# A change to a kernel

A Trainium2 kernel in Tile for eight cores. Each change is traced through the code before it is run; then its result is given, and at the end why.

## The inputs

From the reference program:

~~~python
D_MODEL = 1024
BATCH = 1
SEQ = 512
DEPTH = 2
MEM_LEN = 256
RET_HEADS = 4
RET_DK = 64
RET_DV = 128
RET_CHUNK = 256
MOBA_HEADS = 4
MOBA_DH = 64
MOBA_BLOCK = 256
MOBA_TOPK = 3
MOBA_QCHUNK = 32
MEM_HEADS = 4
MEM_DH = 64
N_GROUPS = 4
EXPERTS_PER_GROUP = 4
N_EXPERTS = N_GROUPS * EXPERTS_PER_GROUP
TOPK_IN_GROUP = 2
EXPERT_FF = 512
EPS = 1e-6
PAD_MULT = 256
RET_QK = RET_HEADS * RET_DK
RET_V = RET_HEADS * RET_DV
MOBA_W = MOBA_HEADS * MOBA_DH
MEM_W = MEM_HEADS * MEM_DH
D_MIX = RET_V + MOBA_W + MEM_W
IN_SPLITS = [RET_QK, RET_QK, RET_V, RET_V, MOBA_W, MOBA_W, MOBA_W, MEM_W]
D_IN = sum(IN_SPLITS)
SPLIT_POINTS = [int(v) for v in np.cumsum(IN_SPLITS)[:-1]]
kernel_name = "hymba_retention_moba_memory_hmoe"
_drawn_inputs = setup_float32
def setup_float32(seed: int = 0) -> dict:
    key = jax.random.key(0)
    ks = jax.random.split(key, 24)
    f32 = jnp.float32
    def nrm(k, shape, fan_in):
        return jax.random.normal(k, shape, f32) * (fan_in ** -0.5)
    def gain(k, shape):
        return 1.0 + 0.02 * jax.random.normal(k, shape, f32)
    return {
        "x": jax.random.normal(ks[0], (BATCH, SEQ, D_MODEL), f32),
        "mem": jax.random.normal(ks[1], (BATCH, MEM_LEN, D_MODEL), f32),
        "norm1_g": gain(ks[2], (DEPTH, D_MODEL)),
        "w_in": nrm(ks[3], (DEPTH, D_MODEL, D_IN), D_MODEL),
        "ret_norm_g": gain(ks[4], (DEPTH, RET_HEADS, RET_DV)),
        "moba_qn_g": gain(ks[5], (DEPTH, MOBA_DH)),
        "moba_kn_g": gain(ks[6], (DEPTH, MOBA_DH)),
        "mem_norm_g": gain(ks[7], (DEPTH, D_MODEL)),
        "w_mem_kv": nrm(ks[8], (DEPTH, D_MODEL, 2 * MEM_W), D_MODEL),
        "mem_qn_g": gain(ks[9], (DEPTH, MEM_DH)),
        "mem_kn_g": gain(ks[10], (DEPTH, MEM_DH)),
        "w_out": nrm(ks[11], (DEPTH, D_MIX, D_MODEL), D_MIX),
        "norm2_g": gain(ks[12], (DEPTH, D_MODEL)),
        "w_router_grp": nrm(ks[13], (DEPTH, D_MODEL, N_GROUPS), D_MODEL),
        "b_router_grp": 0.01 * jax.random.normal(ks[14], (DEPTH, N_GROUPS), f32),
        "w_router_exp": nrm(ks[15], (DEPTH, D_MODEL, N_EXPERTS), D_MODEL),
        "b_router_exp": 0.01 * jax.random.normal(ks[16], (DEPTH, N_EXPERTS), f32),
        "w_exp_gate": nrm(ks[17], (DEPTH, N_EXPERTS, D_MODEL, EXPERT_FF), D_MODEL),
        "w_exp_up": nrm(ks[18], (DEPTH, N_EXPERTS, D_MODEL, EXPERT_FF), D_MODEL),
        "w_exp_down": nrm(ks[19], (DEPTH, N_EXPERTS, EXPERT_FF, D_MODEL), EXPERT_FF),
    }
def setup_float32(seed=0):
    import zlib
    import numpy as np
    out = dict(_drawn_inputs(seed))
    spreads = {}
    factors = {'moba_qn_g': 4.79,
     'moba_kn_g': 4.806,
     'mem_norm_g': 5.296,
     'mem_qn_g': 7.809,
     'mem_kn_g': 8.0,
     'b_router_exp': 3.018,
     'ret_norm_g': 2.91}
    for name, (base, spread) in spreads.items():
        noise = np.random.default_rng([zlib.crc32(name.encode()), seed]).standard_normal(out[name].shape)
        drawn = base * np.exp(spread * noise) if base else spread * noise
        out[name] = __import__('jax').numpy.asarray(drawn.astype(out[name].dtype))
    for name, factor in factors.items():
        out[name] = (out[name] * factor).astype(out[name].dtype)
    return out
def setup_inputs():
    return {k: jnp.asarray(v).astype(jnp.bfloat16) for k, v in setup_float32(0).items()}
~~~

## The kernel

This version passes the check below. Parts that the changes do not touch are left out, as marked.

~~~python
import numpy as np
import ml_dtypes
import concourse.bass as bass
from concourse import mybir
BF = mybir.dt.bfloat16
F16 = mybir.dt.float16
F32 = mybir.dt.float32
I32 = mybir.dt.int32
A = mybir.AluOpType
AF = mybir.ActivationFunctionType
AX = mybir.AxisListType
G8 = [list(range(8))]
EPS = 1e-6
C = 96
ROUNDS = -(-512 // C)
def input_shard_spec():
    ex = (None, ("core_a", "core_b", "hbm"), None, None)
    return {
        "w_out": (None, None, "hbm"),
        "w_router_grp": (None, "hbm", None),
        "w_router_exp": (None, "hbm", None),
        "w_exp_gate": ex,
        "w_exp_up": ex,
        "w_exp_down": ex,
    }
# ... lines 26 to 53 left out
def kernel(tc, ins, outs):
    nc = tc.nc
    V, S, T, P, SY = nc.vector, nc.scalar, nc.tensor, nc.gpsimd, nc.sync
# ... lines 57 to 70 left out
    def ps(dt=F32):
        if over[0]:
            return pd.tile([128, 512 if dt == F32 else 1024], dt, tag="pd", name="pdt")
        return pp.tile([128, 512 if dt == F32 else 1024], dt, tag="ps", name="pst")
    TAGS = {"hT0": "bigA", "hT1": "bigA", "xa0": "bigA", "xa1": "bigA", "fa": "bigA", "yx0": "bigA", "yx1": "bigA",
# ... lines 76 to 78 left out
            "xgT0": "xgT", "xgT1": "xgT", "ksq": "m3", "kn": "m10",
            "sqj": "sqj", "sqj2": "m13", "PT": "m8", "hth0": "m12", "hth1": "m13", "tg": "m7",
            "Pm": "m2"}
    BUFS = {"bigA": 2, "xres": 2}
    def sb(shape, dt, name, pool=None, **k):
        if pool is None and name in TAGS:
            k["tag"] = TAGS[name]
            if k["tag"] in BUFS and BUFS[k["tag"]] > 1:
                k["bufs"] = BUFS[k["tag"]]
        return (pool or ap_).tile(shape, dt, name=name, **k)
    def dep(later, earlier, sync=True):
        tc.add_manual_dep(later.ins, earlier.ins.name,
                          mybir.DependencyInfo(mybir.DependencyClass.Sync if sync else mybir.DependencyClass.NoSync,
                                               mybir.DependencyReason.DATA), reason="order")
    cid = sb([128, 128], BF, "cid", cp)
    S.dma_start(out=cid[:], in_=dr["cb"][:, 0, :])
    vrow = sb([8, 128], BF, "vrow", cp)
    S.dma_start(out=vrow[:], in_=ins["norm1_g"][0].rearrange("(k p) -> k p", p=128))
# ... lines 97 to 101 left out
    S.dma_start(out=vrow3[:], in_=ins["mem_norm_g"][:, :].rearrange("l (k p) -> (l k) p", p=128))
# ... lines 103 to 118 left out
    COLS = ((0, 64, hd * 64 + q4 * 1536), (64, 64, hd * 64 + q4 * 1536 + 256),
            (128, 64, hd * 128 + q4 * 1792 - hq * 64 + 512), (192, 64, hd * 128 + q4 * 1472 - hq * 64 + 576),
            (256, 128, hd * 128 + 1024))
    def load_win(l, part=range(5), gate=None):
        wv = ins["w_in"][l].rearrange("(k p) n -> p k n", p=128)
        for a in part:
            c0, n, off = COLS[a]
            off = nc.s_assert_within(SY.snap(off), 0, 2560 - n, skip_runtime_bounds_check_because="pid < 8 bounds every column offset")
            d = SY.dma_start(out=wi[l][:, :, c0:c0 + n], in_=wv[:, :, bass.ds(off, n)])
            if gate is not None:
                dep(d, gate)
    load_win(0, range(4))
    wm = [sb([128, 8, 128], BF, f"wm{l}", wp) for l in range(2)]
    def load_wm(l):
        v = ins["w_mem_kv"][l].rearrange("(k p) n -> p k n", p=128)
        SY.dma_start(out=wm[l][:, :, 0:64], in_=v[:, :, bass.ds(hd * 64, 64)])
        SY.dma_start(out=wm[l][:, :, 64:128], in_=v[:, :, bass.ds(hd * 64 + 256, 64)])
# ... lines 136 to 160 left out
    def load_wout(l, gate=None):
        w = ins["w_out"][l]
        for d in (SY.dma_start(out=wo[l][:, 0:4, :], in_=w[0:512, :].rearrange("(k p) n -> p k n", p=128)),
                  SY.dma_start(out=wo[l][0:64, 4:8, :], in_=w[512:768, :].rearrange("(k p) n -> p k n", p=64)),
                  SY.dma_start(out=wo[l][64:128, 4:8, :], in_=w[768:1024, :].rearrange("(k p) n -> p k n", p=64))):
            if gate is not None:
                dep(d, gate)
    def load_moe(l, part, gate=None, half=None):
        e, kind = part
        t, n = {"g": (wg, "w_exp_gate"), "u": (wu, "w_exp_up"), "d": (wd, "w_exp_down")}[kind]
        ks = slice(0, t[l].shape[2]) if half is None else slice(4 * half, 4 * half + 4)
        d = SY.dma_start(out=t[l][:, e, ks], in_=ins[n][l, e].rearrange("(k p) n -> p k n", p=128)[:, ks])
        if gate is not None:
            dep(d, gate)
    load_wout(0)
    def load_router(l):
        SY.dma_start(out=wr[l][:, :, 0:4], in_=ins["w_router_grp"][l].rearrange("(k p) n -> p k n", p=128))
        SY.dma_start(out=wr[l][:, :, 4:20], in_=ins["w_router_exp"][l].rearrange("(k p) n -> p k n", p=128))
        SY.dma_start(out=bb[l][:, 0:4], in_=ins["b_router_grp"][l:l + 1, :].to_broadcast([128, 4]))
        SY.dma_start(out=bb[l][:, 4:20], in_=ins["b_router_exp"][l:l + 1, :].to_broadcast([128, 16]))
# ... lines 181 to 196 left out
    def warm(n, lhs=None, p=None):
        p = ps() if p is None else p
        m = None
        for _ in range(n):
            m = T.matmul(p[:], lhsT=(ones_16[:] if lhs is None else lhs), rhs=wrm[:], start=True, stop=True)
        return m
# ... lines 203 to 212 left out
    def rcol_from(ss, n, name):
        sd = sb([128, n], F32, name + "_sd")
        S.activation(sd[:], ss, AF.Sqrt, bias=eps[:], scale=1.0 / 1024)
        r = sb([128, n], F32, name)
        V.reciprocal(r[:], sd[:])
        return r
    def newton_steps(out, t, a, iters):
        r = [lambda: V.tensor_scalar(out=a.bitcast(I32), in0=t.bitcast(I32), scalar1=1, scalar2=None, op0=A.arith_shift_right),
             lambda: V.tensor_scalar(out=out.bitcast(I32), in0=a.bitcast(I32), scalar1=-1, scalar2=0x5F3759DF, op0=A.mult, op1=A.add)]
        for _ in range(iters):
            r += [lambda: V.tensor_tensor(out=a, in0=out, in1=out, op=A.mult),
                  lambda: V.scalar_tensor_tensor(out=a, in0=a, scalar=-0.5, in1=t, op0=A.mult, op1=A.mult),
                  lambda: V.scalar_tensor_tensor(out=out, in0=a, scalar=1.5, in1=out, op0=A.add, op1=A.mult)]
        return r
    def newton(out, t, a, iters):
        for f in newton_steps(out, t, a, iters):
            f()
    def weave(*lists):
        lists = [list(x) for x in lists]
        while any(lists):
            for x in lists:
                if x:
                    x.pop(0)()
    hT0 = sb([128, 4, 2, 4, 128], F16, "hT0")
    ss0 = sb([128, 4], F32, "ss0")
    sqj = sb([128, 1024], BF, "sqj")
    sqj2 = sb([128, 1024], BF, "sqj2")
    S.activation(sqj[:], x_sb[:, 0, :], AF.Square, accum_out=ss0[:, 0:1])
    for c in range(2):
        for k2 in range(4):
# ... lines 243 to 247 left out
            for a in range(2):
# ... lines 249 to 253 left out
                else:
                    eva = S.activation(dst, src, AF.Copy, scale=vec[:, k:k + 1])
        if c == 0:
            warm(3)
    sq3 = V.tensor_tensor_reduce(out=sqj2[:], in0=x_sb[:, 3, :], in1=x_sb[:, 3, :], scale=1.0, scalar=0.0,
                                 op0=A.mult, op1=A.add, accum_out=ss0[:, 3:4])
    dep(sq3, evl, False)
    for i in (1, 2):
        sqa = S.activation(sqj[:], x_sb[:, i, :], AF.Square, accum_out=ss0[:, i:i + 1])
        dep(sqa, eva, False)
    rc0 = sb([128, 4], F32, "rc0")
# ... lines 265 to 269 left out
    def eps0():
        V.tensor_scalar(out=ev0[:], in0=ss0[:], scalar1=EPS / 1024, scalar2=EPS * EPS, op0=A.mult, op1=A.add)
# ... lines 272 to 278 left out
    V.tensor_scalar(out=vec2[:, 16:18], in0=vec2[:, 16:18], scalar1=0.5, scalar2=None, op0=A.mult)
# ... lines 280 to 297 left out
        def rest():
            (P if l else V).tensor_tensor(out=whi[:, :, 64:128], in0=wm[l][:, :, 64:128], in1=gb, op=A.mult)
# ... lines 300 to 316 left out
    def mem_sq_v(junk):
        V.tensor_tensor_reduce(out=junk, in0=mem_sb[:, 0, :], in1=mem_sb[:, 0, :], scale=1.0, scalar=0.0, op0=A.mult, op1=A.add,
                               accum_out=ssm[:, 0:1])
    def mem_sq():
        S.activation(sqj[:], mem_sb[:, 1, :], AF.Square, accum_out=ssm[:, 1:2])
        nt = sb([128, 2], F32, "nwt2")
        na = sb([128, 2], F32, "nwa2")
        return [lambda: V.tensor_scalar(out=nt[:], in0=ssm[:], scalar1=1.0 / 1024, scalar2=EPS, op0=A.mult, op1=A.add),
                lambda: V.tensor_scalar(out=evm[:], in0=nt[:], scalar1=EPS, scalar2=None, op0=A.mult)
                ] + newton_steps(rcm[:], nt[:], na[:], 2)
    def mem_kv_mm(l):
        pk = ps()
        for i in range(2):
            for k in range(8):
                mt = memT[:, k, i * 128:(i + 1) * 128]
                T.matmul(pk[:, i * 128:(i + 1) * 128], lhsT=mt, rhs=whl[l][:, k, 0:128], start=(k == 0), stop=False)
                T.matmul(pk[:, i * 128:i * 128 + 64], lhsT=mt, rhs=whl[l][:, k, 128:192], start=False, stop=(k == 7))
        return pk[:, 0:256].rearrange("p (i c) -> p i c", i=2)
    def mem_kv_fin(l, pkv, kvs=None):
# ... lines 336 to 343 left out
        for i in range(2):
            S.activation(ksq[:, i, :], pkv[:, i, 0:64], AF.Square, accum_out=sk[:, i:i + 1])
        if kvs is not None:
            S.copy(kvs[:], pkv)
            pkv = kvs
        P.memset(vm[:, :, 64:66], 1.0)
        def vals_():
            for i in range(2):
                S.activation(vm[:, i, 0:64], pkv[:, i, 64:128], AF.Copy, scale=rcm[:, i:i + 1])
        ch = [lambda: V.scalar_tensor_tensor(out=gkm[:, l, :], in0=gkb[:, l, 0, :], scalar=0.125, in1=gkb[:, l, 1, :], op0=A.mult, op1=A.mult),
              lambda: V.scalar_tensor_tensor(out=nt[:], in0=sk[:], scalar=1.0 / 64, in1=evm[:], op0=A.mult, op1=A.add)]
        ch += newton_steps(rk[:], nt[:], na[:], 2)
        def mul(dst, i):
            return lambda: V.scalar_tensor_tensor(out=dst[:, i], in0=pkv[:, i, 0:64], scalar=rk[:, i:i + 1], in1=gkm[:, l, :],
                                                  op0=A.mult, op1=A.mult)
# ... lines 359 to 362 left out
    def mem_kT(hl2, act=None):
        pt = ps(F16)
        for i in range(2):
            T.transpose(pt[:, i * 128:(i + 1) * 128], hl2[:, i].rearrange("p a b -> p (a b)"), ident16)
        kt = sb([128, 256], F16, "kT2", tag="kT2")
        (V.tensor_copy if act is None else S.copy)(kt[:], pt[:, 0:256])
        return kt
    kvs = sb([128, 2, 128], F32, "kvs", cp)
    x_own = xo_bf
    def hk(hT, k):
        return hT[:, :, k // 4, k % 4, :]
    def hl(hT, k, i):
        return hT[:, i, k // 4, k % 4, :]
    KA, KB = (0, 1, 4, 5), (2, 3, 6, 7)
    def dup(y, lo, hi):
        return y[lo:hi, :, 0, :], y[lo:hi, :, 1, :]
    def f4(a):
        return a.rearrange("p (j t) -> p j t", j=4)
    def bc3(r, n):
        return r.unsqueeze(2).to_broadcast([r.shape[0], r.shape[1], n])
    def finish(yt, y, gain):
        for h in range(2):
# ... lines 385 to 394 left out
            else:
                S.activation(d, src, AF.Copy, scale=1.0 if gain is None else gain)
    def mix_ret(l, hT, rc, y):
        w = wi[l]
# ... lines 399 to 404 left out
        V.tensor_scalar(out=rh[:], in0=rc[:], scalar1=0.5, scalar2=None, op0=A.mult)
        r2 = sb([128, 4], F32, "rsq", tag="rsq")
        V.tensor_tensor(out=r2[:], in0=rc[:], in1=rc[:], op=A.mult)
        pqk = ps()
        def vg(c0, ks=range(8), p=None):
            if p is None:
                p = pd.tile([128, 512], F32, tag="pd", name="pdt")
            for i in range(4):
                for k in ks:
                    T.matmul(p[:, i * 128:(i + 1) * 128], lhsT=hl(hT, k, i), rhs=w[:, k, c0:c0 + 128], start=(k == 0 and i == 0),
                             stop=(k == 7 and i == 3))
            return p
        def qk(ks):
            for k in ks:
                T.matmul(pqk[:], lhsT=w[:, k, 0:128], rhs=hk(hT, k), start=(k == 0), stop=(k == 7))
# ... lines 420 to 439 left out
        V.tensor_tensor(out=m1[:], in0=qkr[:], in1=rot[:, 0, :], op=A.mult)
        m2 = sb([128, 512], F16, "m2t", tag="m3")
        V.tensor_tensor(out=m2[:], in0=prt[:], in1=rot[:, 1, :], op=A.mult)
        V.tensor_tensor(out=kT[:], in0=m1[64:128, :], in1=m2[64:128, :], op=A.add)
        V.tensor_tensor(out=qT[:], in0=m1[0:64, :], in1=m2[0:64, :], op=A.add)
        for g in range(4):
            S.activation(v[:, g, :], pvv[:, g * 128:(g + 1) * 128], AF.Copy, scale=rc[:, g:g + 1])
        pgg = vg(256)
        for g in range(4):
            S.activation(th[:, g, :], pgg[:, g * 128:(g + 1) * 128], AF.Tanh, scale=rh[:, g:g + 1])
        pt = sb([128, 4, 512], F16, "ptd", tag="m7")
        for kb in range(4):
# ... lines 452 to 458 left out
        for i in range(4):
            for kb in range(i + 1):
                T.matmul(po[:, i * 128:(i + 1) * 128], lhsT=pt[:, kb, (i - kb) * 128:(i - kb + 1) * 128], rhs=v[:, kb, :],
                         start=(kb == 0), stop=(kb == i))
            S.activation(osq[:], po[:, i * 128:(i + 1) * 128], AF.Square, accum_out=so[:, i:i + 1])
        V.scalar_tensor_tensor(out=sg[:], in0=th[:], scalar=1.0, in1=f4(pgg[:]), op0=A.add, op1=A.mult)
        t1 = sb([128, 4, 128], F32, "t1", tag="m13")
        t1_ = V.tensor_tensor(out=t1[:], in0=f4(po[:]), in1=sg[:], op=A.mult)
        V.tensor_tensor(out=so[:], in0=so[:], in1=r2[:], op=A.mult)
# ... lines 468 to 471 left out
        sd = sb([128, 4], F32, "sd", tag="sd")
        S.activation(sd[:], so[:], AF.Sqrt, bias=eps[:], scale=1.0 / 128)
        V.reciprocal(sd[:], sd[:])
        V.tensor_tensor(out=sd[:], in0=sd[:], in1=r2[:], op=A.mult)
# ... lines 476 to 480 left out
    def mix_soft(l, hT, rc, ev, y):
# ... lines 482 to 505 left out
        def proj(c, ks=range(8)):
            if len(pj) == c:
                p = pd.tile([128, 512], F32, tag="pd", name="pdt")
                pj.append(p[:].rearrange("p (i s) -> p i s", i=2))
            for i in range(2):
                for k in ks:
                    T.matmul(pj[c][:, i, :], lhsT=hl(hT, k, 2 * c + i), rhs=w[:, k, 0:256], start=(k == 0 and i == 0), stop=(k == 7 and i == 1))
        def raw(c):
            cs = slice(2 * c, 2 * c + 2)
            p = pj[c]
            q_ = S.activation(sqs[:, cs, :], p[:, :, 0:192], AF.Square)
            S.copy(nr[:, cs, 0, :], p[:, :, 0:64])
            S.copy(nr[:, cs, 1:3, :], p[:, :, 128:192].unsqueeze(2).to_broadcast([128, 2, 2, 64]))
            return q_
        def norms(c):
            cs = slice(2 * c, 2 * c + 2)
            return [lambda: V.tensor_reduce(out=nt[:, cs, :], in_=sqs[:, cs, :].rearrange("p i (h d) -> p i h d", h=3), axis=AX.X, op=A.add),
                    lambda: V.scalar_tensor_tensor(out=nt[:, cs, :], in0=nt[:, cs, :], scalar=1.0 / 64, in1=bc3(ev[:, cs], 3),
                                                   op0=A.mult, op1=A.add)
                    ] + newton_steps(fac[:, cs, :], nt[:, cs, :], na[:, cs, :], 2) + [
                lambda: V.tensor_tensor(out=nr[:, cs, 3, :], in0=pj[c][:, :, 64:128], in1=bc3(fac[:, cs, 1], 64), op=A.mult)]
        def vals(c):
            for i in range(2):
                g = 2 * c + i
                S.activation(va[:, g, 0:64], pj[c][:, i, 192:256], AF.Copy, scale=rc[:, g:g + 1])
        def qTr(c):
            p1 = ps(F16)
            for i in range(2):
                T.transpose(p1[0:64, i * 128:(i + 1) * 128], nr[:, 2 * c + i, 0, :], ident16)
            S.copy(qT[:, 256 * c:256 * c + 256], p1[0:64, 0:256])
        def cqT(c):
            p1 = ps(F16)
            for i in range(2):
                T.transpose(p1[:, i * 128:(i + 1) * 128], nr[:, 2 * c + i, 1:3, :].rearrange("p a b -> p (a b)"), ident16)
            S.copy(cq[:, 256 * c:256 * c + 256], p1[:, 0:256])
        def kTr(c):
            p1 = pd.tile([128, 1024], F16, tag="pd", name="pdt") if l else ps(F16)
            for i in range(2):
                T.transpose(p1[0:64, i * 128:(i + 1) * 128], nr[:, 2 * c + i, 3, :], ident16)
            S.activation(kT[:, 256 * c:256 * c + 256], p1[0:64, 0:256], AF.Copy, scale=vk[0:64, l:l + 1])
        def mem_mm(h, n=0):
            p = ps()
            warm(n, p=p)
            for a in range(2):
                i = 2 * h + a
                T.matmul(p[:, a * 256:(a + 1) * 256], lhsT=cq[:, i * 128:(i + 1) * 128], rhs=kT2[:], start=True, stop=True)
            rs = slice(2 * h, 2 * h + 2)
            def exps():
                for a in range(2):
                    i = 2 * h + a
                    S.activation(pM[:, 2 * i:2 * i + 2, :].rearrange("p a b -> p (a b)"), p[:, a * 256:(a + 1) * 256], AF.Exp,
                                 bias=nb[:, i, 1:2], scale=fac[:, i, 2:3])
            return [lambda: V.tensor_reduce(out=mx[:, rs, 1], in_=p[:].rearrange("p (a m) -> p a m", a=2), axis=AX.X, op=A.max),
                    lambda: V.scalar_tensor_tensor(out=nb[:, rs, 1], in0=mx[:, rs, 1], scalar=-1.0, in1=fac[:, rs, 2],
                                                   op0=A.mult, op1=A.mult)], exps
        def moba_mm(i, nw=0):
            n = (i + 1) * 128
            b0 = i * (i + 1) // 2
            p = ps()
            warm(nw, p=p)
            T.matmul(p[:, 0:n], lhsT=qT[:, i * 128:n], rhs=kT[:, 0:n], start=True, stop=False)
            T.matmul(p[:, i * 128:n], lhsT=identb, rhs=mS, start=False, stop=True)
            def exps():
                S.activation(pS[:, b0:b0 + i + 1, :].rearrange("p a b -> p (a b)"), p[:, 0:n], AF.Exp, bias=nb[:, i, 0:1],
                             scale=fac[:, i, 0:1])
            return [lambda: V.tensor_reduce(out=mx[:, i, 0:1], in_=p[:, 0:n], axis=AX.X, op=A.max),
                    lambda: V.scalar_tensor_tensor(out=nb[:, i, 0:1], in0=mx[:, i, 0:1], scalar=-1.0, in1=fac[:, i, 0:1],
                                                   op0=A.mult, op1=A.mult)], exps
        def mobaT(lo, hi):
            p = ps(F16)
            for b in range(lo, hi):
                T.transpose(p[:, (b - lo) * 128:(b - lo + 1) * 128], pS[:, b, :], ident16)
            V.tensor_copy(tS[:, lo:hi, :].rearrange("p a b -> p (a b)"), p[:, 0:(hi - lo) * 128])
        def memTr(h):
            p = ps(F16)
            for b in range(4):
                T.transpose(p[:, b * 128:(b + 1) * 128], pM[:, 4 * h + b, :], ident16)
            d = tM[:, 4 * h:4 * h + 4, :].rearrange("p a b -> p (a b)")
            V.tensor_copy(d, p[:, 0:512])
        def mobaPV():
            po = ps()
            for i in range(4):
                for kb in range(i + 1):
                    T.matmul(po[:, i * 66:(i + 1) * 66], lhsT=tS[:, i * (i + 1) // 2 + kb, :], rhs=va[:, kb, :], start=(kb == 0), stop=(kb == i))
            pov = po[:, 0:264].rearrange("p (i s) -> p i s", i=4)
            def scale_():
                V.reciprocal(den[:, :, 0], pov[:, :, 64])
                V.tensor_tensor(out=yt[:, :, 0:64], in0=pov[:, :, 0:64], in1=bc3(den[:, :, 0], 64), op=A.mult)
            return scale_
        def memPV():
            pom = ps()
            for i in range(4):
                for kb in range(2):
                    T.matmul(pom[:, i * 66:(i + 1) * 66], lhsT=tM[:, 2 * i + kb, :], rhs=vm[:, kb, :], start=(kb == 0), stop=(kb == 1))
            pov = pom[:, 0:264].rearrange("p (i s) -> p i s", i=4)
            def scale_():
                V.reciprocal(den[:, :, 1], pov[:, :, 64])
                V.tensor_tensor(out=yt[:, :, 64:128], in0=pov[:, :, 0:64], in1=bc3(den[:, :, 1], 64), op=A.mult)
            return scale_
        if l:
            for c in range(2):
                proj(c, KA)
            proj(0, KB)
        else:
            proj(0)
        raw(0)
        if l:
            proj(1, KB)
            raw(1)
            cqT(0)
            qTr(0)
            warm(2)
            cqT(1)
            qTr(1)
            vals(0)
            vals(1)
            r0, x0 = mem_mm(0)
            r1, x1 = mem_mm(1)
            n0, n1 = norms(0), norms(1)
            weave(n0[0:3])
            weave(n0[3:-1], n1[0:6])
            weave(n0[-1:])
            weave(n1[6:-1], r0)
            weave(n1[-1:], r1)
            warm(2)
            kTr(0)
            x0()
            ra, xa_ = moba_mm(0, 2)
            rb, xb_ = moba_mm(1)
            kTr(1)
            x1()
            r2_, x2 = moba_mm(2)
            r3, x3 = moba_mm(3)
            weave(ra, rb)
            xa_()
            xb_()
            weave(r2_)
            x2()
            weave(r3)
            x3()
            memTr(0)
            memTr(1)
            mobaT(0, 6)
            sc_ = memPV()
            mobaT(6, 10)
            sc_()
            mobaPV()()
            warm(2)
            finish(yt, y, None)
            warm(7)
        else:
            mem_sq_v(pM[:].rearrange("p a b -> p (a b)").bitcast(BF))
            eps0()
            wv = mem_w(0)
            ev_ = mem_T()
            mn = mem_sq()
            n0, n1 = norms(0), norms(1)
            weave(n0[0:1])
            wv()
            weave(ev_)
            proj(1)
            raw(1)
            pkv = mem_kv_mm(0)
            hl2, vm, ch, vm_ = mem_kv_fin(0, pkv, kvs)
            qTr(0)
            cqT(0)
            weave(n0[1:5], rcs[0:4], mn[0:2])
            weave(n0[5:-1], mn[2:6], rcs[4:8])
            weave(n0[-1:], n1[0:1])
            warm(1)
            kTr(0)
            weave(ch[0:5], n1[1:5], mn[6:], rcs[8:])
            qTr(1)
            cqT(1)
            weave(ch[5:10], n1[5:-1])
            vals(0)
            vals(1)
            vm_()
            ra, xa_ = moba_mm(0)
            rb, xb_ = moba_mm(1)
            weave(n1[-1:] + [ra[0], ch[10], ch[11], rb[0], ch[12], ra[1], ch[13], rb[1]])
            warm(3)
            kTr(1)
            r2_, x2 = moba_mm(2)
            r3, x3 = moba_mm(3)
            xa_()
            xb_()
            kT2 = mem_kT(hl2, True)
            r0, x0 = mem_mm(0)
            r1, x1 = mem_mm(1)
            weave(r2_)
            x2()
            weave(r3)
            mem_w(1)()
            x3()
            weave(r0)
            x0()
            weave(r1)
            x1()
            mobaT(0, 6)
            mobaT(6, 10)
            memTr(0)
            sc_ = mobaPV()
            memTr(1)
            sc_()
            warm(2)
            memPV()()
            warm(3)
            finish(yt, y, None)
            warm(5)
    rc, ev, hT = rc0, ev0, hT0
    for l in range(2):
        y = sb([128, 4, 2, 128], F16, f"y{l}")
        with tc.If(pid < 4) as cmp:
            mix_ret(l, hT, rc, y)
        with cmp.Else():
            with tc.manual_schedule(engines={mybir.EngineType.PE, mybir.EngineType.Activation, mybir.EngineType.DVE, mybir.EngineType.Pool}):
                mix_soft(l, hT, rc, ev, y)
        yr = sb([128, 8, 128], F16, f"yr{l}")
        with tc.collective(replica_groups=G8, shared_outs=[yr[:]], sems=1) as cc:
            inc = cc.remote_dma_broadcast_einops(yr[:], y[:].rearrange("p j b t -> p (j b) t"), remote_sem=cc.sems[0],
                                                 rearrange="R p S t -> S p R t")
            if l == 0:
                pv4 = ps(BF)
                T.transpose(pv4[:, 0:24], vrow4[:, :], identb[0:24, 0:24])
                V.tensor_copy(vec4[:], pv4[:, 0:24])
            warm(4 if l else 3)
            cc.wait_inc(cc.sems[0], inc, acquire=[yr[:]])
        yo32 = sb([128, 1024], F32, f"yo{l}", tag="yo")
        P.memset(yo32[:], 0.0)
        yo = yo32[:].bitcast(F16).rearrange("p (k f) -> p k f", k=8)
        xm = sb([128, 512], F32, f"xm{l}")
        xg = sb([128, 512], F16, f"xg{l}")
        xgT = sb([128, 4, 128], F16, f"xgT{l}")
        sq2 = sb([128, 2], F32, f"sq2{l}")
        for h in range(2):
            cs = slice(h * 256, h * 256 + 256)
            po = ps()
            for k in range(8):
                m = T.matmul(po[:, 0:256], lhsT=yr[:, k, :], rhs=wo[l][:, k, cs], start=(k == 0), stop=(k == 7))
                if k == 0 and h == 0:
                    e2 = m
            V.tensor_tensor(out=xg[:, cs], in0=po[:, 0:256], in1=x_own[:, cs], op=A.add)
            V.tensor_tensor(out=xm[:, cs], in0=po[:, 0:256], in1=x_own[:, cs], op=A.add)
            S.activation(sqj[:, 0:256], xm[:, cs], AF.Square, accum_out=sq2[:, h:h + 1])
        if l == 0:
            load_moe(0, (1, "g"), e2, 1)
        else:
            wd[1] = sb([128, 2, 4, 1024], BF, "wd1", wp, tag="wd")
            load_moe(1, (1, "u"), e2, 0)
        st = sb([128, 24], F32, f"st{l}")
        V.memset(st[:, 21:24], 0.0)
        for h in range(2):
            g = 16 + 4 * l + 2 * h
            ptx = ps(F16)
            for kk in range(2):
                if h and kk:
                    ptx = ps(F16)
                T.transpose(ptx[:, kk * 128:(kk + 1) * 128], xg[:, (2 * h + kk) * 128:(2 * h + kk + 1) * 128], ident16)
                if h and kk:
                    V.tensor_scalar(out=xgT[:, 3, :], in0=ptx[:, 128:256], scalar1=vec4[:, g + 1:g + 2], scalar2=None, op0=A.mult)
                else:
                    S.activation(xgT[:, 2 * h + kk, :], ptx[:, kk * 128:(kk + 1) * 128], AF.Copy, scale=vec4[:, g + kk:g + kk + 1])
        V.tensor_tensor(out=st[:, 20:21], in0=sq2[:, 0:1], in1=sq2[:, 1:2], op=A.add)
        pl = ps()
        for kk in range(4):
            T.matmul(pl[:, 0:20], lhsT=xgT[:, kk, :], rhs=wr[l][:, kk, :], start=(kk == 0), stop=(kk == 3))
        V.tensor_copy(st[:, 0:20], pl[:, 0:20])
        xa = sb([128, 8, 512], F16, f"xa{l}")
        sa = sb([128, 8, 24], F32, f"sa{l}")
        with tc.collective(replica_groups=G8, shared_outs=[xa[:], sa[:]], sems=2) as cc:
            inc2 = cc.remote_dma_broadcast_einops(sa[:], st[:], remote_sem=cc.sems[1], repeat="R p f -> S p R f")
            inc = cc.remote_dma_broadcast_einops(xa[:], xg[:], remote_sem=cc.sems[0], repeat="R p f -> S p R f")
            cc.wait_inc(cc.sems[1], inc2, acquire=[sa[:]])
            cc.wait_inc(cc.sems[0], inc, acquire=[xa[:]])
        ms = es2.enter_context(tc.manual_schedule(engines={mybir.EngineType.PE, mybir.EngineType.Activation, mybir.EngineType.DVE}))
        if l == 0:
            wm_ = None
            pkv = mem_kv_mm(1)
            warm(8)
        else:
            wm_ = warm(16, xgT[:, 0, :])
        yoA = memT[:].bitcast(F16)
        P.memset(memT[:].rearrange("p k f -> p (k f)").bitcast(F32), 0.0)
        sm = sb([128, 4, 24], F32, f"sm{l}")
        sav = sa[:].rearrange("p (j b) f -> p j b f", b=2)
        e3 = V.tensor_tensor(out=sm[:, :, 20:21], in0=sav[:, :, 0, 20:21], in1=sav[:, :, 1, 20:21], op=A.add)
        V.tensor_tensor(out=sm[:, :, 0:20], in0=sav[:, :, 0, 0:20], in1=sav[:, :, 1, 0:20], op=A.add)
        sd2 = sb([128, 4], F32, f"r2_{l}_sd")
        S.activation(sd2[:], sm[:, :, 20], AF.Sqrt, bias=eps[:], scale=1.0 / 1024)
        r2 = sb([128, 4], F32, f"r2_{l}")
        if l == 0:
            mst["hl2"], mst["vm"], ch_, vm_ = mem_kv_fin(1, pkv, kvs)
            vm_()
        S.activation(jk[:], eps[:], AF.Exp)
        lg = sb([128, 4, 20], F32, f"lg{l}")
        V.tensor_tensor(out=lg[:], in0=bb[l][:].unsqueeze(1).to_broadcast([128, 4, 20]), in1=sd2[:].unsqueeze(2).to_broadcast([128, 4, 20]), op=A.mult)
        V.tensor_tensor(out=lg[:], in0=lg[:], in1=sm[:, :, 0:20], op=A.add)
        if l == 0:
            for part in ((1, "u"), (0, "d"), (1, "d")):
                load_moe(0, part, e3)
            wi[1] = sb([128, 8, 384], BF, "wi1", wp, tag="wi")
            load_win(1, gate=e3)
            load_router(1)
        else:
            load_moe(1, (1, "u"), e3, 1)
            load_moe(1, (0, "d"), e3)
            load_moe(1, (1, "d"), e3)
        gmax = sb([128, 4], F32, f"gmax{l}")
        em = sb([128, 4, 4], F32, f"em{l}")
        emv, myv = lg[:, :, bass.ds((pid // 2) * 4 + 4, 4)], lg[:, :, bass.ds(pid * 2 + 4, 2)]
        my = sb([128, 4, 2], F32, f"my{l}")
        cmp_ = sb([128, 4, 2, 4], F32, f"cmp{l}")
        V.tensor_tensor(out=cmp_[:], in0=emv.unsqueeze(2).to_broadcast([128, 4, 2, 4]),
                        in1=myv.unsqueeze(3).to_broadcast([128, 4, 2, 4]), op=A.is_gt)
        V.tensor_reduce(out=gmax[:], in_=lg[:, :, 0:4], axis=AX.X, op=A.max)
        sg_ = sb([128, 4], F32, f"selg{l}")
        above = sb([128, 4, 2], F32, f"above{l}")
        V.tensor_reduce(out=above[:], in_=cmp_[:], axis=AX.X, op=A.add)
        V.tensor_tensor(out=sg_[:].unsqueeze(2), in0=lg[:, :, bass.ds(pid // 2, 1)], in1=gmax[:].unsqueeze(2), op=A.is_ge)
        selb = sb([128, 8], BF, f"selb{l}")
        sel = selb[:].rearrange("p (a b) -> p a b", b=2)
        V.scalar_tensor_tensor(out=sel, in0=above[:], scalar=1.5, in1=sg_[:].unsqueeze(2).to_broadcast([128, 4, 2]),
                               op0=A.is_lt, op1=A.mult)
        V.reciprocal(r2[:], sd2[:])
        pp_ = ps()
        T.matmul(pp_[:, 0:8], lhsT=tri, rhs=selb[:], start=True, stop=False)
        for i in range(3):
            n = 3 - i
            T.matmul(pp_[:, 2 * (i + 1):8].rearrange("p (a b) -> p a b", b=2), lhsT=onesb,
                     rhs=selb[:, 2 * i:2 * i + 2].unsqueeze(1).to_broadcast([128, n, 2]), start=False, stop=(i == 2))
        pc = ps()
        for i in range(4):
            T.matmul(pc[0:1, 0:2], lhsT=onesb[:, 0:1], rhs=selb[:, 2 * i:2 * i + 2], start=(i == 0), stop=(i == 3))
        warm(4 if l else 2)
        posm = sb([128, 4, 2], F32, f"posm{l}")
        V.scalar_tensor_tensor(out=posm[:].rearrange("p a b -> p (a b)"), in0=pp_[:, 0:8], scalar=1.0,
                               in1=selb[:], op0=A.add, op1=A.mult)
        def build(r):
            Pm = sb([128, 4, 2, C], F16, f"Pm{l}", tag="m2")
            iot = io
            if r:
                iot = sb([128, C], F16, "iot", tag="iot")
                V.tensor_scalar(out=iot[:], in0=io[:], scalar1=float(r * C), scalar2=None, op0=A.add)
            for i in range(4):
                for e in range(2):
                    b_ = (P if i == 3 and r == 0 else V).tensor_scalar(out=Pm[:, i, e, :], in0=iot[:], scalar1=posm[:, i, e:e + 1],
                                                                       scalar2=r2[:, i:i + 1], op0=A.is_equal, op1=A.mult)
                    if i == 3:
                        last = b_
                    else:
                        lastv = b_
            return Pm, last, lastv
        Pm0, pml, pmv = build(0)
        cnt = sb([1, 1], F32, f"cnt{l}")
        V.tensor_reduce(out=cnt[:], in_=pc[0:1, 0:2], axis=AX.X, op=A.max)
        cnti = sb([1, 1], I32, f"cnti{l}")
        V.tensor_copy(cnti[:], cnt[:])
        m1 = sb([128, 4], F32, f"eta{l}")
        V.tensor_copy(em[:], emv)
        V.tensor_copy(my[:], myv)
        late = V.tensor_reduce(out=m1[:], in_=em[:], axis=AX.X, op=A.max)
        eq = sb([128, 4, 4], F32, f"eq{l}")
        V.tensor_tensor(out=eq[:], in0=em[:], in1=m1[:].unsqueeze(2).to_broadcast([128, 4, 4]), op=A.is_equal)
        V.scalar_tensor_tensor(out=eq[:], in0=eq[:], scalar=-1e30, in1=em[:], op0=A.mult, op1=A.add)
        m2 = sb([128, 4], F32, f"etb{l}")
        V.tensor_reduce(out=m2[:], in_=eq[:], axis=AX.X, op=A.max)
        ex = sb([128, 4, 7], F32, f"ex{l}")
        late = V.tensor_tensor(out=ex[:, :, 0:4], in0=lg[:, :, 0:4], in1=gmax[:].unsqueeze(2).to_broadcast([128, 4, 4]), op=A.subtract)
        V.tensor_tensor(out=ex[:, :, 4:5], in0=m2[:].unsqueeze(2), in1=m1[:].unsqueeze(2), op=A.subtract)
        V.tensor_tensor(out=ex[:, :, 5:7], in0=my[:], in1=m1[:].unsqueeze(2).to_broadcast([128, 4, 2]), op=A.subtract)
        V.tensor_tensor(out=ex[:], in0=ex[:], in1=r2[:].unsqueeze(2).to_broadcast([128, 4, 7]), op=A.mult)
        ysb = sb([128, 2, 8, 256], F16, f"ys{l}")
        ys = [ysb[:, h] for h in range(2)]
        def gather(Pm):
            tg = sb([128, 8, 2, C], F16, "tg", tag="tg")
            def ev(p, k, eng):
                n = len(k)
                if eng is V:
                    V.tensor_tensor(out=tg[:, k[0]:k[0] + n].rearrange("p a e c -> p a (e c)"),
                                    in0=p[:, 0:n * 2 * C].rearrange("p (a s) -> p a s", a=n),
                                    in1=vec4[:, 8 * l + k[0]:8 * l + k[0] + n].unsqueeze(2).to_broadcast([128, n, 2 * C]), op=A.mult)
                else:
                    for a in range(n):
                        S.activation(tg[:, k[a]].rearrange("p e c -> p (e c)"), p[:, a * 2 * C:(a + 1) * 2 * C], AF.Copy,
                                     scale=vec4[:, 8 * l + k[a]:8 * l + k[a] + 1])
            def mm(p, k, i, a, st, sp):
                T.matmul(p[:, a * 2 * C:(a + 1) * 2 * C], lhsT=xa[:, 2 * i + k // 4, (k % 4) * 128:(k % 4 + 1) * 128],
                         rhs=Pm[:, i].rearrange("p e c -> p (e c)"), start=st, stop=sp)
            if over[0]:
                for k2 in range(4):
                    p = ps()
                    for a in range(2):
                        for i in range(4):
                            mm(p, 2 * k2 + a, i, a, i == 0, i == 3)
                    ev(p, (2 * k2, 2 * k2 + 1), S if k2 % 2 else V)
                return tg
            plan = [((0, 1), (2, 3)), ((4, 5),), ((6,),), ((7,),)]
            banks = []
            for part in plan:
                pk = [ps() for _ in part]
                for i in range(4):
                    for p, ks in zip(pk, part):
                        for a, k in enumerate(ks):
                            mm(p, k, i, a, i == 0 and a == 0, i == 3 and a == len(ks) - 1)
                banks += list(zip(pk, part))
            for (p, ks), eng in zip(banks, (S, S, V, S, V)):
                ev(p, ks, eng)
            return tg
        def slots(Pm, sfx):
            pw = ps()
            for e in range(2):
                for i in range(4):
                    T.matmul(pw[0:C, e:e + 1], lhsT=Pm[:, i, e, :], rhs=wtb[:, i, e:e + 1], start=(i == 0), stop=(i == 3))
            ws = sb([C, 2], F32, "ws", tag="ws" + sfx)
            V.tensor_scalar(out=ws[:], in0=pw[0:C, 0:2], scalar1=0.5, scalar2=None, op0=A.mult)
            return ws
        def slotT(Pm, sfx):
            ptp = ps(F16)
            for e in range(2):
                for i in range(4):
                    T.transpose(ptp[0:C, (e * 4 + i) * 128:(e * 4 + i + 1) * 128], Pm[:, i, e, :], ident16)
            PT = sb([C, 2, 4, 128], F16, "PTs", tag="m9" if sfx else "PT")
            S.copy(PT[:, 0].rearrange("p b c -> p (b c)"), ptp[0:C, 0:512])
            V.tensor_copy(PT[:, 1].rearrange("p b c -> p (b c)"), ptp[0:C, 512:1024])
            return PT
        def gate_up(tg, e, sfx):
            pg_, pu = ps(), ps()
            for f in range(4):
                for k in range(8):
                    T.matmul(pg_[:, f * C:(f + 1) * C], lhsT=wg[l][:, e, k, f * 128:(f + 1) * 128], rhs=tg[:, k, e, :], start=(k == 0), stop=(k == 7))
            for f in range(4):
                for k in range(8):
                    T.matmul(pu[:, f * C:(f + 1) * C], lhsT=wu[l][:, e, k, f * 128:(f + 1) * 128], rhs=tg[:, k, e, :], start=(k == 0), stop=(k == 7))
            th = sb([128, 4 * C], F32, f"hth{e}", tag=f"hth{e}")
            S.activation(th[:], pg_[:, 0:4 * C], AF.Tanh, scale=0.5)
            V.scalar_tensor_tensor(out=th[:], in0=th[:], scalar=1.0, in1=pg_[:, 0:4 * C], op0=A.add, op1=A.mult)
            hid = sb([128, 4, C], F16, f"hid{e}", tag=f"m{4 + e}" if sfx else f"hid{e}")
            V.tensor_tensor(out=hid[:].rearrange("p a b -> p (a b)"), in0=th[:], in1=pu[:, 0:4 * C], op=A.mult)
            return hid
        def down_mm(hid, e, h):
            p = ps()
            for f in range(4):
                T.matmul(p[0:C, :], lhsT=hid[:, f, :], rhs=wd[l][:, e, f, :].rearrange("p (b g c) -> p g b c", b=2, g=2)[:, h],
                         start=(f == 0), stop=(f == 3))
            return p
        def down_ev(p, e, ws, sfx=""):
            ye = sb([C, 512], F16, f"yeh{e}", tag=("m6", "m11")[e]) if sfx else sb([C, 512], F16, f"yeh{e}", tag=f"yeh{e}", bufs=2)
            if e == 0:
                S.activation(ye[:], p[0:C, :], AF.Copy, scale=ws[:, e:e + 1])
            else:
                V.tensor_scalar(out=ye[:], in0=p[0:C, :], scalar1=ws[:, e:e + 1], scalar2=None, op0=A.mult)
            return ye
        def half_rows(t, i):
            return t[:, 2 * i:2 * i + 2, :].rearrange("p b f -> p (b f)")
        def pre_mm(extra):
            r = {}
            for i in (2,):
                r[i] = ps()
                T.matmul(r[i][:], lhsT=ident16, rhs=half_rows(extra, i), start=True, stop=False)
            return r
        def scatter(yv, PT, dst, extra=None, pre=None):
            for i in range(4):
                pre_i = pre is not None and i in pre
                p = pre[i] if pre_i else ps()
                d = half_rows(dst, i)
                for e in range(2):
                    T.matmul(p[:], lhsT=PT[:, e, i, :], rhs=yv[e][:], start=(e == 0 and not pre_i), stop=(e == 1))
                if pre_i:
                    S.copy(d, p[:])
                else:
                    V.tensor_tensor(out=d, in0=p[:], in1=d if extra is None else half_rows(extra, i), op=A.add)
# ... lines 978 to 980 left out
        V.tensor_reduce(out=gs[:], in_=ex[:, :, 0:4], axis=AX.X, op=A.add)
        den = sb([128, 4], F32, f"den{l}")
        V.scalar_tensor_tensor(out=den[:], in0=ex[:, :, 4], scalar=1.0, in1=gs[:], op0=A.add, op1=A.mult)
        V.reciprocal(den[:], den[:])
        var = sb([128, 4], F32, f"var{l}")
        V.tensor_scalar(out=var[:], in0=sm[:, :, 20], scalar1=1.0 / 1024, scalar2=EPS, op0=A.mult, op1=A.add)
        V.tensor_tensor(out=den[:], in0=den[:], in1=var[:], op=A.mult)
        wt = sb([128, 4, 2], F32, f"wt{l}")
        V.tensor_tensor(out=wt[:], in0=ex[:, :, 5:7], in1=den[:].unsqueeze(2).to_broadcast([128, 4, 2]), op=A.mult)
        wtb = sb([128, 4, 2], BF, f"wtb{l}")
        V.tensor_tensor(out=wtb[:], in0=wt[:], in1=sel, op=A.mult)
# ... lines 992 to 1019 left out
        if l == 0:
            xmh = sb([128, 512], F16, "xmh", tag="m3")
            xml = sb([128, 512], F16, "xml", tag="m1")
            late = P.tensor_copy(xmh[:], xm[:])
            dep(late, pml, False)
            P.tensor_tensor(out=xml[:], in0=xm[:], in1=xmh[:], op=A.subtract)
            x_own = sb([128, 512], F32, "x_own1")
            s1 = sb([128, 2], F32, "s1")
# ... lines 1028 to 1036 left out
        def reduce_T(h):
            for fb in range(2):
# ... lines 1039 to 1048 left out
                else:
                    S.activation(xhT[:, xs], p[:, fs], AF.Copy, scale=g)
        def reduce_half(h, w_):
            p = ps()
            for k in range(8):
                m = T.matmul(p[:, 0:256], lhsT=ident16, rhs=yx[h][:, k, :], start=(k == 0), stop=(k == 7))
                if k == 0 and w_ is not None:
                    dep(m, w_, False)
            cs = slice(h * 256, h * 256 + 256)
            if l == 0:
                V.tensor_tensor(out=x_own[:, cs], in0=p[:, 0:256], in1=xm[:, cs], op=A.add)
                S.activation(sqj[:, 0:256], x_own[:, cs], AF.Square, accum_out=s1[:, h:h + 1])
            else:
                V.tensor_tensor(out=fo[:, cs], in0=p[:, 0:256], in1=xm[:, cs], op=A.add)
        with tc.collective(replica_groups=G8, shared_outs=[yx[0], yx[1]] + shared, sems=5 - l) as cc:
            inc = cc.remote_dma_broadcast_einops(yx[0], ys[0], remote_sem=cc.sems[0], rearrange="R p S f -> S p R f")
# ... lines 1065 to 1111 left out
~~~

## The check

Each version is built for the chip and then run in the instruction-level simulator with its race detector on. The run must end, and the outputs must be finite and agree with the reference within bounds. A version can fail by a data race, a semaphore race, a deadlock, NaN or inf, wrong values, a read of memory that it has not written, or a refusal by the build. The simulator fills memory that was never written with NaN and refuses most reads of bytes that still belong to an earlier tile. Tile gives a tile its slot at its first write; tiles of one tag take their slots in the order in which the code first writes them, while other ready work may be reordered; a deadlock over slots is found when the kernel is built.

## Change 1, to the kernel above

~~~diff
--- before.py
+++ after.py
@@ -747,7 +747,8 @@
                     e2 = m
             V.tensor_tensor(out=xg[:, cs], in0=po[:, 0:256], in1=x_own[:, cs], op=A.add)
             V.tensor_tensor(out=xm[:, cs], in0=po[:, 0:256], in1=x_own[:, cs], op=A.add)
-            S.activation(sqj[:, 0:256], xm[:, cs], AF.Square, accum_out=sq2[:, h:h + 1])
+            if h == 0:
+                S.activation(sqj[:, 0:256], xm[:, cs], AF.Square, accum_out=sq2[:, h:h + 1])
         if l == 0:
             load_moe(0, (1, "g"), e2, 1)
         else:
@@ -766,6 +767,8 @@
                     V.tensor_scalar(out=xgT[:, 3, :], in0=ptx[:, 128:256], scalar1=vec4[:, g + 1:g + 2], scalar2=None, op0=A.mult)
                 else:
                     S.activation(xgT[:, 2 * h + kk, :], ptx[:, kk * 128:(kk + 1) * 128], AF.Copy, scale=vec4[:, g + kk:g + kk + 1])
+        V.tensor_tensor_reduce(out=sqj2[:, 0:256], in0=xm[:, 256:512], in1=xm[:, 256:512], scale=1.0, scalar=0.0, op0=A.mult, op1=A.add,
+                               accum_out=sq2[:, 1:2])
         V.tensor_tensor(out=st[:, 20:21], in0=sq2[:, 0:1], in1=sq2[:, 1:2], op=A.add)
         pl = ps()
         for kk in range(4):
~~~

### Trace

1. The hunks, in diff order.
   - Hunk 1 makes the ScalarE square of `xm[:, cs]` run only for `h == 0`. It touches junk tile `sqj[:, 0:256]` and `sq2[:, 0:1]`.
   - Hunk 2 adds a VectorE `tensor_tensor_reduce` over `xm[:, 256:512]`, with junk output `sqj2[:, 0:256]` and sum to `sq2[:, 1:2]`. It sits between the xgT evictions and the add into `st[:, 20:21]`. No PSUM bank, semaphore or remote shape changes.

2. Hunk 1, by trips. At h=0, cs is 0:256 and ScalarE writes `sq2[:, 0:1]`. At h=1, cs is 256:512 and ScalarE now writes nothing. Does `sq2[:, 1:2]` stay unwritten? Its reader is `V.tensor_tensor(out=st[:, 20:21], in0=sq2[:, 0:1], in1=sq2[:, 1:2], op=A.add)`, and the new line stands before it and writes exactly that column. The column is filled in both layers.

3. Value. The old sum was Square over xm columns 256..511. The new one is the product of the same 256 columns with itself, scale 1.0, op1 add. `sq3` has the same form and is scaled 1.0 with scalar 0.0. Both sums come from fp32 operands, so the statistic agrees up to rounding.

4. Operands. xm is fp32 [128, 512] in SBUF, and both inputs start at partition 0, so the different-quadrant case in the Trainium skill's VectorE page does not arise. The output is 256 bf16 elements in SBUF, inside the 1024 of sqj2. The form is already used in `mem_sq_v`, with the junk in bf16.

5. Same-engine order. The next VectorE instruction reads the accumulator output. The skill's VectorE page warns that DRAIN does not make that safe without a semaphore. Here both accesses are to tile `sq2`, whose read-after-write is tracked, and this code is outside any `manual_schedule` (`ms` is entered only after the second collective). The dependency gets its wait.

6. Who owns the bytes of sqj2? `sqj2 = sb([128, 1024], BF, "sqj2")` is created once in the prologue, and TAGS holds `"sqj2": "m13"`. The companion `sqj` has its own tag `"sqj"`, which is why the old square could use it anywhere. Tag m13 also carries `t1 = sb([128, 4, 128], F32, "t1", tag="m13")` in mix_ret and, through `"hth1": "m13"`, the hth1 tile of each expert phase. sqj2 takes 2048 bytes per partition, t1 2048, hth1 4*96*4 = 1536: one slot, shared in time.

7. How many slots does m13 have? `BUFS = {"bigA": 2, "xres": 2}` gives extra buffers only to those tags, and neither `t1` nor `hth1` passes `bufs`. The creation of pool `ap_` is left out, so its default is not visible; the per-tag override of 2 points to 1.

8. Slot order for m13. sqj2 is first written by `sq3` in the prologue. Before the change that was its only printed access, so its release followed sq3 and t1 could enter. After the change sqj2 has accessors `sq3`, the added instruction of l=0 and that of l=1. A release depends on all accessors, so it now follows the added instruction of layer 1.

9. Run the chain for l=0. `t1_` is t1's first write and needs the m13 slot, so it waits for the release of sqj2. That release waits for the added reduce, which reads xm. xm comes from `po`, whose matmuls read `yr[:, k, :]`. yr is filled by the broadcast of y, and y is written in mix_ret from work that follows t1. The added reduce therefore waits for t1, and t1 for the added reduce. Even without that data path, the l=1 access keeps the slot past hth1 of l=0, whose result leads to layer 1's xm.

10. Could it turn into a stale access instead, with t1 taking the bytes while sqj2 is still live? That would need a release ahead of a recorded accessor. The release rule makes it wait, so the cycle is met first, while the schedule is being built.

11. Remaining places. ScalarE has one instruction fewer per layer, and no wait or `dep` names it. `e2` is still taken from the k=0, h=0 matmul. The statistics broadcast still sends a fully written st: columns 0:20, 20 and 21:24.

12. Weighing. Values, operands and ordering of sq2 close. The open fault is the reuse of a prologue tile whose one-slot tag is needed by t1 and hth1 in between; with one slot it holds on every schedule. The only doubt is the unseen default of `ap_`. The forecast is a slot deadlock found at build.

Verdict before the run: it deadlocks (chance of passing: 6 in 100).

### Result

The version deadlocked.

~~~text
concourse.bass_interp.DeadlockException: Deadlock detected!
Tile yo0_845 (needed by I-846, InstMemset from kernel.py::735) is waiting for a slot of tag 'yo' of pool 'ap' (bufs=1); all of that tag's slots are held by mem_sb_148.
Tile t1_452 (needed by I-300, BassTileConditionalBlock from kernel.py::719) is waiting for a slot of tag 'm13' of pool 'ap' (bufs=1); all of that tag's slots are held by sqj2_214.
If the tiles on a line above must be live at the same time, raise bufs= for their tag or give some of them another tag.
Core 0, ins I-836, InstRemoteDMABroadcastHostgenTriggerAnt from kernel.py::726 deadlocked waiting for instruction I-464, InstTensorScalarPtr from kernel.py::394 to complete in instruction I-836
Core 0, ins I-836, InstRemoteDMABroadcastHostgenTriggerAnt from kernel.py::726 deadlocked waiting for instruction I-820, InstTensorCopy from kernel.py::392 to complete in instruction I-836
Core 0, ins I-836, InstRemoteDMABroadcastHostgenTriggerAnt from kernel.py::726 deadlocked waiting for instruction I-468, InstActivation from kernel.py::396 to complete in instruction I-836
Core 0, ins I-836, InstRemoteDMABroadcastHostgenTriggerAnt from kernel.py::726 deadlocked waiting for instruction I-824, InstActivation from kernel.py::396 to complete in instruction I-836
Core 0, ins I-838, InstMatmult from kernel.py::730 deadlocked waiting for instruction I-826, InstMatmult from kernel.py::201 to start in instruction I-838
Core 0, ins I-838, InstMatmult from kernel.py::730 deadlocked waiting for instruction I-470, InstMatmult from kernel.py::201 to start in instruction I-838
Core 0, ins I-839, InstTensorCopy from kernel.py::731 deadlocked waiting for instruction I-838, InstMatmult from kernel.py::730 to complete in instruction I-839
Core 0, ins I-839, InstTensorCopy from kernel.py::731 deadlocked waiting for instruction I-826, InstMatmult from kernel.py::201 to start in instruction I-839
[cut]
~~~

## Trying a fix

Step 9 found this: `t1_452` waits for the one `m13` slot, held by `sqj2_214`, at the layer 0 block. The `mem_sb_148` line likely follows, its reads lying in that block. The junk needs a tile outside `m13`; `sqj` has its own tag.

~~~diff
--- before.py
+++ after.py
@@ -768,5 +768,5 @@
                 else:
                     S.activation(xgT[:, 2 * h + kk, :], ptx[:, kk * 128:(kk + 1) * 128], AF.Copy, scale=vec4[:, g + kk:g + kk + 1])
-        V.tensor_tensor_reduce(out=sqj2[:, 0:256], in0=xm[:, 256:512], in1=xm[:, 256:512], scale=1.0, scalar=0.0, op0=A.mult, op1=A.add,
+        V.tensor_tensor_reduce(out=sqj[:, 0:256], in0=xm[:, 256:512], in1=xm[:, 256:512], scale=1.0, scalar=0.0, op0=A.mult, op1=A.add,
                                accum_out=sq2[:, 1:2])
         V.tensor_tensor(out=st[:, 20:21], in0=sq2[:, 0:1], in1=sq2[:, 1:2], op=A.add)
~~~

`sqj2` again ends at `sq3`, so `t1` and `hth1` can take `m13`. `sqj` is already held across both layers and adds no space. VectorE now writes bytes that ScalarE also writes, but both are tracked writes of one tile, and every wait points backwards in program order. The sum is unchanged. The remaining doubt is a hidden use of the tag `sqj` in a left-out line, which is small. Chance of passing: 93 in 100.

The patched version passed the check.

The run confirms that moving the junk output ends the slot wait and that no second fault shows; the patched version was not run on a chip. The patch cures the fault and keeps the change's split of the squares. It adds a wait: the reduce overwrites `sqj[:, 0:256]`, so it follows the h=0 square, whose sum the next add needs anyway. The doubt about a hidden `sqj` tag was a guess at left-out lines.

## Why change 1 failed

Tile's rule decides the case: a tile gives up its slot only after all its accessors, and the next tile of the tag gets the slot at its first write. Before the change the last printed accessor of `sqj2` was `sq3` in the prologue, so the slot came free before the `If` that holds `t1`. The tile `sqj` is safe for the later work because its printed accesses already ran past the mixer and no printed tile of another name shares its tag.

On a chip. The build stops while the instructions are being ordered, so no program exists and nothing reaches a chip.

The trace in hindsight. The forecast was right, and by the real cause: steps 8 and 9 decided it, and both hold.

Step 7 rested on the left-out creation of `ap_`; the message prints `bufs=1` and settles it. Step 9's link from `t1` to `y` passes through partly left-out lines of `mix_ret`; the message names the whole conditional block as waiting for `t1_452`, which settles that link too. Step 9's further claim about `hth1` and layer 1 was not run separately. Step 5 places the added line outside any `manual_schedule`; for layer 1 that rests on left-out lines that would close `es2`. Step 10's question of stale bytes is settled by the build stopping first.

The trace did not foresee the `yo` line. In the patched version that wait is gone too, with nothing changed for `mem_sb` or `yo`, so it was a consequence of the blocked conditional block.

To carry over. When a new instruction uses an old scratch tile, look up the tile's tag and slot count, and check whether a tile of the same tag is first written between the old last access and the new one, in work the new instruction depends on.
